# A change to a kernel

A Trainium2 kernel in Tile for eight cores. Each change is traced through the code before it is run; then its result is given, and at the end why.

## The inputs

From the reference program:

~~~python
D_MODEL = 2048
BATCH = 1
SEQ = 256
DEPTH = 1
SSD_WIDTH = D_MODEL
SSD_HEADDIM = 64
SSD_HEADS = SSD_WIDTH // SSD_HEADDIM
SSD_GROUPS = 4
SSD_STATE = 128
SSD_CONV_K = 3
SSD_CHUNK = 128
SC_WIDTH = D_MODEL
SC_GROUPS = 32
SC_CONV_K = 3
MIX_WIDTH = SSD_WIDTH + SC_WIDTH
XBC_WIDTH = SSD_WIDTH + 2 * SSD_GROUPS * SSD_STATE
IN_COLS = SSD_WIDTH + XBC_WIDTH + 2 * SSD_HEADS + 3 * SC_WIDTH
PEER_HEADS = 8
N_KEYS = 128
N_EXPERTS = N_KEYS * N_KEYS
PEER_TOPK = 16
D_QUERY = 512
PEER_TOKEN_BLOCK = 128
DEEPNORM_ALPHA = (2.0 * DEPTH) ** 0.25
DEEPNORM_BETA = (8.0 * DEPTH) ** -0.25
NORM_EPS = 1e-5
DT_MIN = 0.001
DT_MAX = 0.1
A_MIN = 1.0
A_MAX = 16.0
kernel_name = 'hymba_bissd_shortconv_peer_deepnorm_adaln'
_drawn_inputs = setup_float32
def setup_float32(seed: int = 0) -> dict:
    key = jax.random.key(0)
    ks = jax.random.split(key, 24)
    f32 = jnp.float32
    L = DEPTH
    def nrm(k, shape, std):
        return jax.random.normal(k, shape, f32) * std
    def dt_bias(k):
        dt = jnp.exp(jax.random.uniform(k, (L, SSD_HEADS), f32, math.log(DT_MIN), math.log(DT_MAX)))
        return dt + jnp.log(-jnp.expm1(-dt))
    return {
        'x': nrm(ks[0], (BATCH, SEQ, D_MODEL), 1.0),
        'c': nrm(ks[1], (BATCH, D_MODEL), 1.0),
        'w_ada': nrm(ks[2], (L, D_MODEL, 6 * D_MODEL), D_MODEL ** -0.5),
        'b_ada': nrm(ks[3], (L, 6 * D_MODEL), 0.01),
        'w_in': nrm(ks[4], (L, D_MODEL, IN_COLS), D_MODEL ** -0.5),
        'conv_ssd_w': nrm(ks[5], (L, SSD_CONV_K, XBC_WIDTH), SSD_CONV_K ** -0.5),
        'conv_ssd_b': nrm(ks[6], (L, XBC_WIDTH), 0.01),
        'dt_bias_f': dt_bias(ks[7]),
        'dt_bias_b': dt_bias(ks[8]),
        'a_log_f': jnp.log(jax.random.uniform(ks[9], (L, SSD_HEADS), f32, A_MIN, A_MAX)),
        'a_log_b': jnp.log(jax.random.uniform(ks[10], (L, SSD_HEADS), f32, A_MIN, A_MAX)),
        'd_skip': 1.0 + nrm(ks[11], (L, SSD_HEADS), 0.02),
        'ssd_norm_g': 1.0 + nrm(ks[12], (L, SSD_WIDTH), 0.02),
        'short_conv_w': nrm(ks[13], (L, SC_CONV_K, SC_WIDTH), SC_CONV_K ** -0.5),
        'sc_norm_g': 1.0 + nrm(ks[14], (L, SC_WIDTH), 0.02),
        'w_out': nrm(ks[15], (L, MIX_WIDTH, D_MODEL), DEEPNORM_BETA * MIX_WIDTH ** -0.5),
        'ln1_g': 1.0 + nrm(ks[16], (L, D_MODEL), 0.02),
        'ln1_b': nrm(ks[17], (L, D_MODEL), 0.01),
        'w_query': nrm(ks[18], (L, D_MODEL, PEER_HEADS * D_QUERY), D_MODEL ** -0.5),
        'sub_keys': nrm(ks[19], (L, PEER_HEADS, 2, N_KEYS, D_QUERY // 2), (D_QUERY // 2) ** -0.5),
        'expert_u': nrm(ks[20], (L, N_EXPERTS, D_MODEL), D_MODEL ** -0.5),
        'expert_v': nrm(ks[21], (L, N_EXPERTS, D_MODEL), DEEPNORM_BETA),
        'ln2_g': 1.0 + nrm(ks[22], (L, D_MODEL), 0.02),
        'ln2_b': nrm(ks[23], (L, D_MODEL), 0.01),
    }
def setup_float32(seed=0):
    import zlib
    import numpy as np
    out = dict(_drawn_inputs(seed))
    spreads = {}
    factors = {'conv_ssd_b': 6.164,
     'd_skip': 19.173,
     'ssd_norm_g': 3.68,
     'sc_norm_g': 3.991,
     'ln2_g': 7.794,
     'ln2_b': 16.216,
     'ln1_b': 2.725}
    for name, (base, spread) in spreads.items():
        noise = np.random.default_rng([zlib.crc32(name.encode()), seed]).standard_normal(out[name].shape)
        drawn = base * np.exp(spread * noise) if base else spread * noise
        out[name] = jnp.asarray(drawn.astype(out[name].dtype))
    for name, factor in factors.items():
        out[name] = (out[name] * factor).astype(out[name].dtype)
    return out
def setup_inputs():
    return {k: jnp.asarray(v).astype(jnp.bfloat16) for k, v in setup_float32(0).items()}
~~~

## The kernel

This version passes the check below. Parts that the changes do not touch are left out, as marked.

~~~python
import concourse.bass as bass
from concourse import mybir
from concourse.masks import make_identity
F32 = mybir.dt.float32
BF = mybir.dt.bfloat16
U32 = mybir.dt.uint32
ALU = mybir.AluOpType
ACT = mybir.ActivationFunctionType
AX = mybir.AxisListType
GROUPS = [list(range(8))]
NST = 7
ALPHA = 2.0 ** 0.25
EPS = 1e-5
O_XBC, O_DT, O_GB, O_GC, O_V = 2048, 5120, 5184, 7232, 9280
def input_shard_spec():
    m = ("core_a", "core_b", "hbm")
    return {
        "w_query": (None, None, m),
        "sub_keys": (None, m, None, None, None),
        "expert_u": (None, m, None),
        "expert_v": (None, m, None),
    }
def kernel(tc, ins, outs):
    _body(tc, ins, outs)
def _body(tc, ins, outs, dbg=None):
    nc = tc.nc
    V, S, G, T, SY = nc.vector, nc.scalar, nc.gpsimd, nc.tensor, nc.sync
    def dump(name, ap):
        if dbg and name in dbg:
            SY.dma_start(out=dbg[name][:], in_=ap)
    loads = []
    DEPTH = 3
    def after(i, j):
        tc.add_manual_dep(
            i.ins,
            j.ins.name,
            mybir.DependencyInfo(mybir.DependencyClass.Sync, mybir.DependencyReason.DATA),
            reason="bounded load queue",
        )
    def load(out, in_, gate=None):
        i = SY.dma_start(out=out, in_=in_)
        if gate is not None:
            after(i, gate)
        if len(loads) >= DEPTH:
            after(i, loads[-DEPTH])
        loads.append(i)
        return i
    def bc(ap, axis, shape):
        return ap.unsqueeze(axis).to_broadcast(shape)
    def gather(out_ap, in_ap, pattern, kind="repeat"):
        with tc.collective(replica_groups=GROUPS, shared_outs=[out_ap], sems=1) as cc:
            (recv,) = cc.sems
            inc = cc.remote_dma_broadcast_einops(out_ap, in_ap, remote_sem=recv, **{kind: pattern})
            cc.wait_inc(recv, inc, acquire=[out_ap])
    class Gathers:
        def __init__(self, *outs_):
            self.outs = outs_
        def __enter__(self):
            self.cm = tc.collective(replica_groups=GROUPS, shared_outs=list(self.outs), sems=len(self.outs))
            self.cc = self.cm.__enter__()
            self.incs = {}
            return self
        def send(self, n, in_ap, pattern, kind="repeat"):
            self.incs[n] = self.cc.remote_dma_broadcast_einops(self.outs[n], in_ap, remote_sem=self.cc.sems[n], **{kind: pattern})
        def __exit__(self, *exc):
            if exc[0] is None:
                for n in range(len(self.outs)):
                    self.cc.wait_inc(self.cc.sems[n], self.incs[n], acquire=[self.outs[n]])
            return self.cm.__exit__(*exc)
    from contextlib import ExitStack
    es = ExitStack()
    with es:
# ... lines 73 to 75 left out
        s8 = pool("s8", 5)
# ... lines 77 to 79 left out
        tmp = eg.__enter__()
        def w8(name):
            return wp.tile([128, 16, 256], BF, name=name, tag="w8")
        def big(name, shape=(128, 8, 512)):
            return s8.tile(list(shape), BF, name=name, tag="s8")
        def mm(shape=(128, 512), dt=F32):
            return ps.tile(list(shape), dt, name="mm", tag="mm", bufs=4)
        def kload(t, src, gate=None):
            for h in range(2):
                g = gate[h] if isinstance(gate, tuple) else gate
                load(t[:, h * 8 : h * 8 + 8, :], src[h * 1024 : h * 1024 + 1024, :].rearrange("(k p) c -> p k c", p=128), g)
        def trp(shape, dt=BF):
            return ps.tile(list(shape), dt, name="tr", tag="tr", bufs=2)
        def sml(shape, dt=F32):
            return ps.tile(list(shape), dt, name="sm", tag="sm", bufs=2)
        crow = cst.tile([16, 128], BF, name="crow")
# ... lines 96 to 100 left out
        brow = cst.tile([6, 256], BF, name="brow")
        SY.dma_start(out=brow[:], in_=ins["b_ada"][0].rearrange("(m c) -> m c", m=6)[:, bass.ds(pid * 256, 256)])
        def ada(m, gate=None):
            t = w8(f"wa{m}")
            kload(t, ins["w_ada"][0][:, bass.ds(pid * 256 + m * 2048, 256)], gate)
            return t
# ... lines 107 to 110 left out
        idf = cst.tile([128, 128], F32, name="idf")
        make_identity(nc, idf[:])
        idb = cst.tile([128, 128], BF, name="idb")
        V.tensor_copy(idb[:], idf[:])
        S.preload_act_table_set("natural_log_exp_and_others")
        vec = cst.tile([13, 256], BF, name="vec")
        rowt = cst.tile([1, 32], BF, name="rowt")
        lrow = cst.tile([32, 256], BF, name="lrow")
        wdt = cst.tile([128, 16, 8], BF, name="wdt")
# ... lines 120 to 122 left out
        def gl(out, in_):
            small.append(G.dma_start(out=out, in_=in_))
# ... lines 125 to 133 left out
        tri = cst.tile([128, 2, 128], BF, name="tri")
# ... lines 135 to 138 left out
        dm = cst.tile([128, 2, 128], BF, name="dm")
        V.tensor_scalar(dm[:], tri[:], -1.0, 1.0, ALU.mult, ALU.add)
        sel = cst.tile([24, 8], BF, name="sel")
        self_ = cst.tile([24, 8], F32, name="self_")
        V.tensor_tensor(self_[:], idf[0:24, 0:8], idf[0:24, 8:16], ALU.add)
        V.tensor_tensor(sel[:], self_[:], idf[0:24, 16:24], ALU.add)
        idbig = cst.tile([128, 128], BF, name="idbig")
        V.tensor_scalar(idbig[:], idf[:], 1.0e30, None, ALU.mult)
        onesb = cst.tile([128, 128], BF, name="onesb")
        V.memset(onesb[:], 1.0)
        onesm = cst.tile([128, 128], BF, name="onesm")
        V.memset(onesm[:], 1.0 / 2048)
        onesn = cst.tile([128, 1], BF, name="onesn")
        V.memset(onesn[:], -1.0 / 2048)
        blk = cst.tile([128, 128], BF, name="blk")
# ... lines 154 to 156 left out
        epsc = cst.tile([128, 3], F32, name="epsc")
        for n, e in enumerate((512 * EPS, 64 * EPS, EPS)):
            V.memset(epsc[:, n : n + 1], e)
        def rsqrt(out, in_, n):
            S.activation(out, in_, ACT.Ln, bias=epsc[:, n : n + 1])
            S.activation(out, out, ACT.Exp, scale=-0.5)
        E = mybir.EngineType
        es.enter_context(tc.manual_schedule(engines={E.PE, E.Activation, E.DVE}))
        pc = trp([128, 16])
        T.transpose(pc[:], crow[:], idb[0:16, 0:16])
        ce = cst.tile([128, 16], F32, name="ce")
        cs = cst.tile([128, 16], F32, name="cs")
# ... lines 169 to 171 left out
        cd = cst.tile([128, 16], F32, name="cd")
        V.tensor_scalar(cd[:], ce[:], 1.0, None, ALU.add)
        V.reciprocal(cd[:], cd[:])
        cg = cst.tile([128, 16], F32, name="cg")
        V.tensor_scalar(cg[:], cs[:], 0.0, None, ALU.is_ge)
        cn = cst.tile([128, 16], F32, name="cn")
        V.tensor_scalar(cn[:], cg[:], -1.0, 1.0, ALU.mult, ALU.add)
        V.tensor_tensor(ce[:], ce[:], cn[:], ALU.mult)
        V.tensor_tensor(ce[:], ce[:], cg[:], ALU.add)
        V.tensor_tensor(ce[:], ce[:], cd[:], ALU.mult)
        V.tensor_tensor(cs[:], cs[:], ce[:], ALU.mult)
        sc2 = cst.tile([128, 16, 2], BF, name="sc2")
        V.tensor_copy(sc2[:, :, 0], cs[:])
        V.tensor_tensor(sc2[:, :, 1], cs[:], sc2[:, :, 0], ALU.subtract)
        bT = cst.tile([128, 6, 2], F32, name="bT")
        pv = trp([128, 2, 6])
        for ct in range(2):
            T.transpose(pv[:, ct, :], brow[:, ct * 128 : ct * 128 + 128], idb[0:6, 0:6])
        V.tensor_copy(bT[:].rearrange("p m c -> p c m"), pv[:])
        def modcol(m, out):
            p = sml([128, 2, 2])
            for ct in range(2):
                for k in range(16):
                    T.matmul(p[:, ct, :], wa[m][:, k, ct * 128 : ct * 128 + 128], sc2[:, k, :], start=k == 0, stop=k == 15)
            t = cst.tile([128, 2], F32, name=f"modt{m}")
            V.tensor_reduce(t[:], p[:], AX.X, ALU.add)
            return V.scalar_tensor_tensor(out, t[:], 1.0 if m in (1, 4) else 0.0, bT[:, m, :], ALU.add, ALU.add)
        xT = big("xT", (128, 16, 256))
        def x_tr(t):
            for a8 in range(2):
                p = trp([128, 8, 128])
                for a in range(8):
                    T.transpose(p[:, a, :], x_sb[:, t, (a8 * 8 + a) * 128 : (a8 * 8 + a + 1) * 128], idb[:])
                (V.tensor_copy if a8 else S.copy)(xT[:, a8 * 8 : a8 * 8 + 8, t * 128 : t * 128 + 128], p[:])
        def warm(n):
            p = mm()
            for _ in range(n):
                T.matmul(p[:], idb[:], wa[1][:, 0:2, :].rearrange("p a b -> p (a b)"), start=True, stop=True)
        x_tr(0)
        m1 = cst.tile([128, 2, 2], F32, name="m1")
        modcol(1, m1[:, 0, :])
        gate1 = modcol(0, m1[:, 1, :])
        e1 = cst.tile([128, 8, 4], F32, name="e1")
        gather(e1[:], m1[:].rearrange("p a b -> p (a b)"), "R p f -> S p R f")
# ... lines 216 to 218 left out
        key = cst.tile([128, 2, 256], BF, name="key")
        for n, k in enumerate(("ln1_g", "ln1_b", "ln2_g", "ln2_b")):
            gl(lrow[8 * n : 8 * n + 8, :], ins[k][0].rearrange("(r c) -> r c", c=256))
        gl(key[:], ins["sub_keys"][0, 0].rearrange("j k d -> k j d"))
        for i in small[5:]:
            after(i, gate1)
        def win(name, pieces, gate=None):
            t = w8(name)
            if len(pieces) == 1:
                kload(t, ins["w_in"][0][:, bass.ds(pieces[0][0], 256)], gate)
                return t
            o = 0
            for off, n in pieces:
                load(t[:, :, o : o + n], ins["w_in"][0][:, bass.ds(off, n)].rearrange("(k p) c -> p k c", p=128), gate)
                o += n
            return t
# ... lines 235 to 244 left out
        for a in range(16):
# ... lines 246 to 248 left out
            else:
                V.tensor_scalar(hT[:, a, :], xT[:, a, :], e1[:, R, ct : ct + 1], e1[:, R, 2 + ct : 3 + ct], ALU.mult, ALU.add)
        dump("hT", hT[:])
        xown = cst.tile([128, 16, 32], F32, name="xown")
        V.tensor_scalar(xown[:], xT[:, :, bass.ds(pid * 32, 32)], ALPHA, None, ALU.mult)
        vT = cst.tile([128, 2, 19], F32, name="vT")
        pv = trp([128, 2, 20])
        T.transpose(pv[:, 0, 0:13], vec[:, 0:128], idb[0:13, 0:13])
        T.transpose(pv[:, 1, 0:9], vec[0:9, 128:256], idb[0:9, 0:9])
        V.tensor_copy(vT[:, 0, 6:19], pv[:, 0, 0:13])
        V.tensor_copy(vT[:, 1, 6:15], pv[:, 1, 0:9])
        V.tensor_scalar(vT[:, :, 6:10], vT[:, :, 6:10], 0.5, None, ALU.mult)
        V.tensor_scalar(vT[:, 0, 15:19], vT[:, 0, 15:19], 0.5, None, ALU.mult)
        gsc = cst.tile([128, 2, 2], F32, name="gsc")
        V.tensor_scalar(gsc[:, 0, :], vT[:, :, 10], 512.0 ** 0.5, None, ALU.mult)
        V.tensor_scalar(gsc[:, 1, :], vT[:, :, 14], 8.0, None, ALU.mult)
        vc = lambda row, c: vT[:, c, row : row + 1]
        def proj(w, c0, n=128):
            p = mm((128, 256))
            for k in range(16):
                T.matmul(p[0:n, :], w[:, k, c0 : c0 + n], hT[:, k, :], start=k == 0, stop=k == 15)
            return p
        def silu(out, src, scale=1.0):
            e = tmp.tile([128, 256], F32, name="sil", tag="sil")
            S.activation(e[:], src, ACT.Tanh, scale=scale)
            return V.scalar_tensor_tensor(out, e[:], 1.0, src, ALU.add, ALU.mult)
        def conv(acc, src, w):
            V.scalar_tensor_tensor(acc[:, 1:256], src[:, 0:255], w[0], acc[:, 1:256], ALU.mult, ALU.add)
            V.scalar_tensor_tensor(acc[:, 0:255], src[:, 1:256], w[2], acc[:, 0:255], ALU.mult, ALU.add)
        pxs = [mm((128, 256)) for _ in range(2)]
        for k in range(16):
            for c in range(2):
                T.matmul(pxs[c][:], w_xs[:, k, c * 128 : c * 128 + 128], hT[:, k, :], start=k == 0, stop=k == 15)
        pdt = sml([128, 2, 8])
        for t in range(2):
            for k in range(16):
                T.matmul(pdt[:, t, :], hT[:, k, t * 128 : t * 128 + 128], wdt[:, k, :], start=k == 0, stop=False)
            T.matmul(pdt[:, t, :], onesb[0:1, :], rowt[:, 0:8], start=False, stop=True)
        pr = sml([128, 20])
        T.matmul(pr[:], onesb[0:1, :], rowt[:, 0:20], start=True, stop=True)
        dexp = cst.tile([1, 256], BF, name="dexp")
        V.tensor_copy(dexp[:].rearrange("o (h q) -> o h q", q=64), rowt[:, 16:20].unsqueeze(2).to_broadcast([1, 4, 64]))
        pd = trp([128, 2], F32)
        for ct in range(2):
            T.matmul(pd[:, ct : ct + 1], dexp[:, ct * 128 : ct * 128 + 128], onesb[0:1, 0:1], start=True, stop=True)
        xsa = []
        for c in range(2):
            acc = tmp.tile([128, 256], F32, name="acc", bufs=3)
# ... lines 297 to 299 left out
        apos = tmp.tile([128, 8], F32, name="apos", bufs=1)
        S.activation(apos[:], pr[:, 8:16], ACT.Exp)
        dcol = cst.tile([128, 2], F32, name="dcol")
        V.tensor_copy(dcol[:], pd[:])
        dt = tmp.tile([128, 2, 8], F32, name="dt", bufs=1)
        dta = tmp.tile([128, 2, 8], F32, name="dta", bufs=1)
        S.activation(dta[:], pdt[:], ACT.Abs)
        S.activation(dta[:], dta[:], ACT.Exp, scale=-1.0)
        S.activation(dta[:], dta[:], ACT.Ln, bias=1.0)
        V.scalar_tensor_tensor(dt[:], pdt[:], 0.0, dta[:], ALU.max, ALU.add)
        adt = tmp.tile([128, 2, 8], F32, name="adt", bufs=1)
        V.tensor_tensor(adt[:], dt[:], bc(apos[:], 1, [128, 2, 8]), ALU.mult)
        adh = tmp.tile([128, 2, 2, 8], BF, name="adh", bufs=1)
        V.tensor_copy(adh[:, 0], adt[:])
# ... lines 314 to 318 left out
        acc = tmp.tile([128, 256], F32, name="acc", bufs=3)
        S.activation(acc[:], p[:], ACT.Identity, scale=vc(16, 0), bias=vc(18, 0))
        conv(acc, p, [vc(15 + j, 0) for j in range(3)])
        bco = tmp.tile([128, 256], BF, name="bco", bufs=1)
# ... lines 323 to 335 left out
        xsf = tmp.tile([128, 2, 256], F32, name="xsf", bufs=1)
        xsb = tmp.tile([128, 2, 256], BF, name="xsb", bufs=1)
        for c in range(2):
            silu(xsf[:, c, :], xsa[c][:])
            S.copy(xsb[:, c, :], xsf[:, c, :])
        sz = tmp.tile([128, 2, 256], F32, name="sz", bufs=1)
        pz = [proj(w_z, c * 128) for c in range(2)]
        pcum = sml([128, 2, 8])
        for e in range(2):
            for m, o, i, c0 in ((mU, 0, 0, 0), (onesb[:], 1, 0, 0), (mU, 1, 1, 0), (mL, 1, 1, 4), (onesb[:], 0, 1, 4), (mL, 0, 0, 4)):
                T.matmul(
                    pcum[:, o, c0 : c0 + 4], m, adh[:, e, i, c0 : c0 + 4],
                    start=e == 0 and o == 0 and c0 == 0, stop=e == 1, skip_group_check=True,
                )
        cum = tmp.tile([128, 2, 8], F32, name="cum", bufs=1)
        cur = tmp.tile([128, 2, 8], F32, name="cur", bufs=1)
        cup = tmp.tile([128, 2, 3, 8], BF, name="cup", bufs=1)
        V.tensor_copy(cur[:], pcum[:])
        V.tensor_tensor(cum[:], cur[:], dta[:], ALU.add)
        for n in range(3):
            V.tensor_copy(cup[:, :, n, :], cur[:])
# ... lines 357 to 360 left out
        xsT = tmp.tile([128, 2, 256], BF, name="xsT", bufs=1)
        p = trp([128, 2, 256])
        for i in range(2):
            for c in range(2):
                T.transpose(p[:, i, c * 128 : c * 128 + 128], xsb[:, c, i * 128 : i * 128 + 128], idb[:])
        S.copy(xsT[:], p[:])
        pct = trp([24, 256])
        for i in range(2):
            T.transpose(pct[:, i * 128 : i * 128 + 128], cup[:, i].rearrange("p n q -> p (n q)"), idb[:])
        cumT = tmp.tile([24, 256], BF, name="cumT", bufs=1)
        S.copy(cumT[:], pct[:])
        bcs = []
        for i in range(2):
            o = tmp.tile([128, 256], BF, name=f"bc{i}", bufs=1)
            V.tensor_copy(o[:].unsqueeze(1), bcall[:, bass.ds(grp + 4 * i, 1), :])
            bcs.append(o)
        gs = tmp.tile([128, 2, 256], F32, name="gs", bufs=1)
        ysc = tmp.tile([128, 2, 256], F32, name="ysc", bufs=1)
        sca = tmp.tile([128, 2, 256], F32, name="sca", bufs=1)
        sq = tmp.tile([128, 2, 256], BF, name="sq", bufs=1)
        def do_gc(c):
            p = proj(w_gc, c * 128)
            S.copy(gs[:, c, :], p[:])
        def do_v(c):
            p = proj(w_v, c * 128)
            u = tmp.tile([128, 256], F32, name="u", bufs=1)
            V.tensor_tensor(u[:], p[:], gs[:, c, :], ALU.mult)
            S.activation(sca[:, c, :], u[:], ACT.Identity, scale=vc(12, c))
            conv(sca[:, c, :], u, [vc(11 + j, c) for j in range(3)])
        def do_gb(c):
            p = proj(w_gb, c * 128)
            V.tensor_tensor(ysc[:, c, :], sca[:, c, :], p[:], ALU.mult)
            S.activation(sq[:, c, :], ysc[:, c, :], ACT.Square)
        yg = tmp.tile([128, 2, 256], F32, name="yg", bufs=1)
        ysq = tmp.tile([128, 2, 256], BF, name="ysq", bufs=1)
        pys = [ps.tile([128, 256], F32, name="py", tag="tr", bufs=2) for _ in range(2)]
        cbm = tmp.tile([128, 2, 384], F32, name="cbm", bufs=1)
        BLK = ([(0, 256, 0, 0), (256, 384, 1, 128)], [(128, 384, 1, 0), (0, 128, 0, 0)])
        def decay(h, d):
            q = 4 * d + h
            pb = mm((128, 384))
            sq_ = sel[:, q : q + 1].to_broadcast([24, 128])
            for lo, hi, l in ((0, 256, 0), (256, 384, 128)) if d == 0 else ((0, 128, 0), (128, 384, 0)):
                T.matmul(pb[:, lo:hi], sq_, cumT[:, l : l + hi - lo], start=lo == 0, stop=False, skip_group_check=True)
            for b, lo in enumerate((0, 256)):
                T.matmul(pb[:, lo : lo + 128], idbig[:], dm[:, d, :], start=False, stop=b == 1, skip_group_check=True)
            L = tmp.tile([128, 384], F32, name="L", bufs=3)
            for a, b, i, l in BLK[d]:
                S.activation(L[:, a:b], pb[:, a:b], ACT.Exp, scale=-1.0, bias=cum[:, i, q : q + 1])
            return L
        def weigh(L, d):
            mt = tmp.tile([128, 384], BF, name="mt", bufs=3)
            V.tensor_tensor(mt[:], L[:], cbm[:, d, :], ALU.mult)
            return mt
        def accum(h, d, mt):
            c, hh = h // 2, h % 2
            for k, (a, b, i, l) in enumerate(BLK[d]):
                T.matmul(
                    pys[c][hh * 64 : hh * 64 + 64, l : l + b - a],
                    xsT[:, i, h * 64 : h * 64 + 64],
                    mt[:, a:b],
                    start=d == 0 and k == 0,
                    stop=d == 1 and k == 1,
                    skip_group_check=True,
                )
        m3 = cst.tile([128, 2], F32, name="m3")
        e3 = cst.tile([128, 8, 2], F32, name="e3")
        work = ((do_gc, 1), (do_v, 0), (do_v, 1), (do_gb, 0))
        for h in range(4):
            Ls = [decay(h, d) for d in range(2)]
            if h == 0:
                do_gc(0)
                pcb = mm((128, 2, 256))
                for i in range(2):
                    T.matmul(pcb[:, i, :], bcs[0][:, i * 128 : i * 128 + 128], bcs[1][:], start=True, stop=True)
                S.copy(cbm[:, 0, 0:256], pcb[:, 0, :])
                V.tensor_copy(cbm[:, 1, 128:384], pcb[:, 1, :])
                S.copy(cbm[:, 0, 256:384], pcb[:, 1, 128:256])
                V.tensor_copy(cbm[:, 1, 0:128], pcb[:, 0, 0:128])
            mts = [weigh(Ls[d], d) for d in range(2)]
# ... lines 441 to 444 left out
            if h == 1:
                modcol(2, m3[:])
                gather(e3[:], m3[:], "R p f -> S p R f")
            if h % 2:
                c = h // 2
                yv = tmp.tile([128, 256], F32, name="yv")
                V.scalar_tensor_tensor(yv[:], xsf[:, c, :], dcol[:, c : c + 1], pys[c][:], ALU.mult, ALU.add)
                V.scalar_tensor_tensor(yg[:, c, :], yv[:], 0.5, sz[:, c, :], ALU.mult, ALU.mult)
                S.activation(ysq[:, c, :], yg[:, c, :], ACT.Square)
        S.preload_act_table_set("natural_log_exp_and_others")
        ev = lambda c: V.tensor_copy if c == "V" else S.copy
        ut, us_, utp = {}, {}, {}
        def u_load(ii, gate=None):
            us_[ii] = st.tile([128, 2048], BF, name="us", tag="st")
            load(us_[ii][:], ins["expert_u"][0][ii * 128 : ii * 128 + 128, :], gate)
        def u_trp(ii):
            utp[ii] = [trp([128, 8, 128]) for _ in range(2)]
            for hf in range(2):
                for a in range(8):
                    T.transpose(utp[ii][hf][:, a, :], us_[ii][:, (hf * 8 + a) * 128 : (hf * 8 + a + 1) * 128], idb[:])
        def u_ev(ii, engs, halves=(0, 1)):
            if ii % 2 == 0 and 0 in halves:
                ut[ii // 2] = wp.tile([128, 2, 16, 128], BF, name=f"ut{ii // 2}", tag="w8")
            for hf in halves:
                ev(engs[hf])(ut[ii // 2][:, ii % 2, hf * 8 : hf * 8 + 8, :], utp[ii][hf][:])
        def u_tr(ii, engs):
            u_trp(ii)
            u_ev(ii, engs)
        ups = {}
        def u_gelu(ii):
            S.activation(act[:, ii, :], ups[ii][:], ACT.Gelu)
        def u_mm(ii, gelu=True):
            p = ups[ii] = mm((128, 256))
            for a in range(16):
                T.matmul(p[:], ut[ii // 2][:, ii % 2, a, :], h2v(a), start=a == 0, stop=a == 15)
            if gelu:
                u_gelu(ii)
        yn = tmp.tile([128, 4, 256], BF, name="yn", bufs=1)
# ... lines 483 to 486 left out
        m2 = cst.tile([128, 2], F32, name="m2")
# ... lines 488 to 493 left out
        def wq_load(j, gate=None):
            wq.append(w8(f"wq{j}"))
            kload(wq[j], ins["w_query"][0][:, j * 256 : j * 256 + 256], gate)
        wq_load(0)
        for ii in range(2, 5):
            u_load(ii)
        e2 = cst.tile([128, 8, 2], F32, name="e2")
        gather(e2[:], m2[:], "R p f -> S p R f")
        do_gb(1)
        kT = cst.tile([128, 4, 128], BF, name="kT")
        p = trp([128, 4, 128])
        for n in range(4):
            T.transpose(p[:, n, :], key[:, n // 2, (n % 2) * 128 : (n % 2) * 128 + 128], idb[:])
        V.tensor_copy(kT[:], p[:])
        lT = cst.tile([128, 4, 16], F32, name="lT")
        ln = lambda n: lT[:, n, :]
        pl = sml([128, 2, 32], BF)
        for ct in range(2):
            T.transpose(pl[:, ct, :], lrow[:, ct * 128 : ct * 128 + 128], idb[0:32, 0:32])
        ssp = cst.tile([128, 2], F32, name="ssp")
        V.tensor_reduce(ssp[:], e2[:, bass.ds(grp * 2, 2), :].rearrange("p r t -> p t r"), AX.X, ALU.add)
        rs = cst.tile([128, 2], F32, name="rs")
        rsqrt(rs[:], ssp[:], 0)
        pq = mm((128, 512))
        for c in range(2):
            T.matmul(pq[:, c * 256 : c * 256 + 256], blk[:], sq[:, c, :], start=True, stop=True)
        rq = tmp.tile([128, 512], F32, name="rq", bufs=1)
        rsqrt(rq[:], pq[:], 1)
        u_trp(0)
        prs = mm((128, 256))
        for t in range(2):
            T.matmul(prs[:, t * 128 : t * 128 + 128], rs[:, t : t + 1].to_broadcast([128, 128]), idf[:], start=True, stop=True)
        for c in range(2):
            V.scalar_tensor_tensor(yn[:, c, :], yg[:, c, :], gsc[:, 0, c : c + 1], prs[:], ALU.mult, ALU.mult)
# ... lines 528 to 531 left out
        ga = cst.tile([128, 32], F32, name="ga")
        V.tensor_scalar(ga[:].rearrange("p (n a) -> p n a", n=2), lT[:, 0:2, :], ALPHA, None, ALU.mult)
        u_ev(0, "VS")
        dump("yn", yn[:])
        m4 = cst.tile([128, 2, 2], F32, name="m4")
        e4 = cst.tile([128, 8, 4], F32, name="e4")
# ... lines 538 to 540 left out
        def wo_mm(h, a, ks):
            if (h, a) not in wops:
                wops[h, a] = mm((128, 128))
            for k in ks:
                y = yn[:, k, :].rearrange("p (s h t) -> p h s t", s=8, h=2)[:, h]
                T.matmul(wops[h, a][:], wo[a // 8][:, k, (a % 8) * 128 : (a % 8) * 128 + 128], y, start=k == 0, stop=k == 3)
        def wo_out(h, a):
            g1c = e3[:, a // 2, a % 2 : a % 2 + 1]
            o = sm_[:, h, :, a, :]
            pv_ = wops[h, a][:].rearrange("p (s t) -> p s t", s=8)
            if a % 2:
                return V.tensor_scalar(o, pv_, g1c, None, ALU.mult)
            return S.activation(o, pv_, ACT.Copy, scale=g1c)
        modcol(4, m4[:, 0, :])
        for a in range(3):
            wo_mm(0, a, (0, 1))
        with Gathers(rm[:, 0], e4[:]) as gx:
            for a in range(16):
                wo_mm(0, a, (2, 3) if a < 3 else (0, 1, 2, 3))
                gate_a = wo_out(0, a)
                if a == 7:
                    modcol(3, m4[:, 1, :])
                    gx.send(1, m4[:].rearrange("p a b -> p (a b)"), "R p f -> S p R f")
            gx.send(0, sm_[:, 0].rearrange("p s a t -> p s (a t)"), "R p S f -> S p R f", "rearrange")
        wq_load(1, gate_a)
        u_load(5)
        eg.__exit__(None, None, None)
        tmp = es.enter_context(tc.sbuf_pool(name="late", bufs=2, reuse_waits="tile"))
        io32 = tmp.tile([128, 128, 16], BF, name="io32", tag="io32", bufs=1)
        G.iota(io32[:], pattern=[[1, 128], [0, 16]], base=0, channel_multiplier=0, allow_small_or_imprecise_dtypes=True)
        v16 = lambda ap: ap.rearrange("p (r c) -> p r c", c=2)
        mod4 = lambda n: e4[:, :, 2 * n : 2 * n + 2]
        g2_ = cst.tile([128, 16], F32, name="g2_")
        b2_ = cst.tile([128, 16], F32, name="b2_")
        act = big("act", (128, 16, 256))
        v1 = tmp.tile([128, 2, 16, 16], F32, name="l1v", tag="lnv", bufs=1)
        vb1 = tmp.tile([128, 2, 16, 32], BF, name="l1vb", tag="lnvb", bufs=2)
        mr1 = tmp.tile([128, 2, 2, 16], F32, name="l1mr", bufs=1)
        hm = tmp.tile([128, 2, 16, 16], BF, name="hm", bufs=1)
        h2 = big("h2", (128, 16, 256))
        h2h = lambda h: h2[:, 8 * h : 8 * h + 8, :]
        h2v = lambda a: h2[:, :, a * 16 : a * 16 + 16]
        B16 = [128, 16, 16]
        psums, pst1 = {}, {}
        def ln1_sum(h):
            psums[h] = mm((128, 256))
            for R in range(8):
                T.matmul(psums[h][:], idb[:], rm[:, h, R, :], start=R == 0, stop=R == 7)
        def ln1_put(h):
            V.tensor_tensor(v1[:, h], xown[:, :, h * 16 : h * 16 + 16], psums[h][:].rearrange("p (a t) -> p a t", a=16), ALU.add)
            S.activation(vb1[:, h, :, 16:32], v1[:, h], ACT.Square)
            V.tensor_copy(vb1[:, h, :, 0:16], v1[:, h])
        def ln1_stat(h):
            pst1[h] = sml([128, 32])
            for a in range(16):
                T.matmul(pst1[h][:], onesm[:], vb1[:, h, a, :], start=a == 0, stop=a == 15)
        def ln1_out(h):
            p, mu, r = pst1[h], mr1[:, h, 0, :], mr1[:, h, 1, :]
            V.tensor_copy(mu, p[:, 0:16])
            V.tensor_tensor(r, mu, mu, ALU.mult)
            V.tensor_tensor(r, p[:, 16:32], r, ALU.subtract)
            rsqrt(r, r, 2)
            ht = tmp.tile(B16, F32, name="ht", tag="cand")
            V.tensor_tensor(v1[:, h], v1[:, h], bc(mu, 1, B16), ALU.subtract)
            V.tensor_tensor(ht[:], v1[:, h], bc(g2_[:], 2, B16), ALU.mult)
            V.tensor_tensor(ht[:], ht[:], bc(r, 1, B16), ALU.mult)
            i = V.tensor_tensor(hm[:, h], ht[:], bc(b2_[:], 2, B16), ALU.add)
            gather(h2h(h), hm[:, h].rearrange("p a t -> p (a t)"), "R p f -> S p R f")
            return i
        for a in range(16):
            wo_mm(1, a, (0, 1, 2, 3))
            gate_b = wo_out(1, a)
            if a == 11:
                ln1_sum(0)
            if a == 13:
                ln1_put(0)
                V.tensor_tensor(v16(g2_[:]), v16(ln(0)), mod4(0), ALU.mult)
                V.tensor_tensor(v16(b2_[:]), v16(ln(1)), mod4(0), ALU.mult)
                V.tensor_tensor(v16(b2_[:]), v16(b2_[:]), mod4(1), ALU.add)
        gather(rm[:, 1], sm_[:, 1].rearrange("p s a t -> p s (a t)"), "R p S f -> S p R f", "rearrange")
        ln1_stat(0)
        u_trp(1)
        ln1_out(0)
        u_ev(1, "SV")
        ln1_sum(1)
        ln1_put(1)
        u_trp(2)
        ln1_stat(1)
        ln1_out(1)
        u_ev(2, "SV")
        x1a = tmp.tile([128, 2, 16, 16], F32, name="x1a", bufs=1)
        def residual():
            for h in range(2):
                V.tensor_tensor(x1a[:, h], v1[:, h], bc(mr1[:, h, 1, :], 1, B16), ALU.mult)
                V.tensor_tensor(x1a[:, h], x1a[:, h], bc(ga[:, 0:16], 2, B16), ALU.mult)
                V.tensor_tensor(x1a[:, h], x1a[:, h], bc(ga[:, 16:32], 2, B16), ALU.add)
        qh = tmp.tile([128, 4, 256], BF, name="qh", bufs=1)
        ql = tmp.tile([128, 4, 256], BF, name="ql", bufs=1)
        scT = tmp.tile([128, 512], F32, name="scT", tag="scT", bufs=1)[:].rearrange("p (j t) -> p j t", j=2)
        scs = []
        cols = lambda h: slice(h * 128, h * 128 + 128)
        def query(h, i):
            p = mm((128, 128))
            for a in range(16):
                g = T.matmul(p[:], wq[i // 2][:, a, (i % 2) * 128 : (i % 2) * 128 + 128], h2h(h)[:, :, a * 16 : a * 16 + 16], start=a == 0, stop=a == 15)
                if i == 0 and a == 0:
                    for ii in range(7, 13) if h else (6,):
                        u_load(ii, g)
            S.copy(qh[:, i, cols(h)], p[:])
            V.tensor_tensor(ql[:, i, cols(h)], p[:], qh[:, i, cols(h)], ALU.subtract)
        def score(h, j):
            p = mm((128, 128))
            for n in range(4):
                i = 2 * j + n % 2
                T.matmul(p[:], kT[:, i, :], (ql if n // 2 else qh)[:, i, cols(h)], start=n == 0, stop=n == 3)
            (S.copy if h else V.tensor_copy)(scT[:, j, cols(h)], p[:])
        def scores(h):
            p = mm((128, 256))
            for j in range(2):
                T.transpose(p[:, j * 128 : j * 128 + 128], scT[:, j, cols(h)], idf[:])
            sc = tmp.tile([128, 2, 128], F32, name="sc")
            S.copy(sc[:], p[:].rearrange("p (j k) -> p j k", j=2))
            scs.append(sc)
        rt = tmp.tile([16, 8, 3, 32], BF, name="rt", bufs=1)
        resbs = []
        ges = []
        def topk(tt):
            sc = scs[tt]
            tv = tmp.tile([128, 2, 16], F32, name="tv")
            ti = tmp.tile([128, 2, 16], U32, name="ti")
# ... lines 671 to 681 left out
            tif = tmp.tile([128, 2, 16], BF, name="tif")
            V.tensor_copy(tif[:], ti[:])
            cand = tmp.tile([128, 16, 16], F32, name="cand")
            V.tensor_tensor(cand[:], bc(tv[:, 0, :], 2, [128, 16, 16]), bc(tv[:, 1, :], 1, [128, 16, 16]), ALU.add)
            yield
            cf = cand[:].rearrange("p a b -> p (a b)")
            sv = tmp.tile([128, 16], F32, name="sv")
            si = tmp.tile([128, 16], U32, name="si")
            nm = tmp.tile([128, 2], F32, name="nm")
# ... lines 691 to 702 left out
            ab = tmp.tile([128, 2, 16], U32, name="ab")
# ... lines 704 to 706 left out
            abf = tmp.tile([128, 2, 16], BF, name="abf")
            V.tensor_copy(abf[:], ab[:])
            yield
            eq = tmp.tile([128, 2, 16, 16], BF, name="eq")
            res = tmp.tile([128, 2, 16], F32, name="res")
            for j in range(2):
                V.tensor_tensor(eq[:, j], bc(abf[:, j, :], 1, [128, 16, 16]), io32[:, 0:16, 0:16], ALU.is_equal)
            yield
            V.tensor_tensor(eq[:], eq[:], bc(tif[:], 3, [128, 2, 16, 16]), ALU.mult)
            yield
            V.tensor_reduce(res[:], eq[:].rearrange("p j n k -> p j k n"), AX.X, ALU.add)
            resb = tmp.tile([128, 3, 16], BF, name="resb")
            resbs.append(resb)
            yield
            V.tensor_copy(resb[:, 0:2, :], res[:])
            yield
        def adv(g, n):
            for _ in range(n):
                next(g, None)
        query(0, 0)
        query(0, 1)
        u_trp(3)
        u_ev(3, "SV")
        query(0, 2)
        score(0, 0)
        query(0, 3)
        u_trp(4)
        score(0, 1)
        u_ev(4, "SS", (0,))
        query(1, 0)
        scores(0)
        u_ev(4, "SS", (1,))
        tk0 = topk(0)
        adv(tk0, 1)
        query(1, 1)
        u_trp(5)
        u_ev(5, "SS", (0,))
        adv(tk0, 2)
        query(1, 2)
        u_ev(5, "SS", (1,))
        score(1, 0)
        adv(tk0, 2)
        query(1, 3)
        adv(tk0, 2)
        score(1, 1)
# ... lines 752 to 756 left out
        for _ in range(20):
            adv(tk0, 1)
            adv(tk1, 1)
        def unit(n, between=None):
            k = n + 5
            if k < 16:
                u_tr(k, "SS" if k < 9 else "VS")
                if k + NST < 16:
                    u_load(k + NST)
            if between:
                between()
            if n:
                u_mm(n)
        def weights():
            for tt in range(2):
                sv, nm = ges[tt]
                ge = tmp.tile([128, 16], F32, name="ge")
                S.activation(ge[:], sv[:], ACT.Exp, bias=nm[:, 0:1], accum_out=nm[:, 1:2])
                V.reciprocal(nm[:, 1:2], nm[:, 1:2])
                V.tensor_scalar(resbs[tt][:, 2, :], ge[:], nm[:, 1:2], None, ALU.mult)
        unit(1)
        unit(2, weights)
        def routes():
            for tt in range(2):
                p = sml([16, 3, 128], BF)
                for n in range(3):
                    T.transpose(p[:, n, :], resbs[tt][:, n, :], idb[:])
                V.tensor_copy(rt[:, :, :, tt * 16 : tt * 16 + 16], p[:].rearrange("k n (s q) -> k s n q", s=8))
        unit(3, routes)
        rr = tmp.tile([128, 96], BF, name="rr", bufs=1)
        gather(rr[:], rt[:].rearrange("k s n t -> k s (n t)"), "R k S f -> S (R k) f", "rearrange")
        wa[5] = ada(5)
        m5 = cst.tile([128, 2], F32, name="m5")
        e5 = cst.tile([128, 8, 2], F32, name="e5")
        unit(4, lambda: modcol(5, m5[:]))
        gather(e5[:], m5[:], "R p f -> S p R f")
        gs_ = big("gsend", (128, 8, 16, 32))
        os_ = {}
        def onehots(t8):
            o1 = tmp.tile([128, 128, 8], BF, name="o1")
            o2 = tmp.tile([128, 128, 8], BF, name="o2")
            row = lambda n: bc(rr[:, 32 * n + t8 * 8 : 32 * n + t8 * 8 + 8], 1, [128, 128, 8])
            i = V.tensor_tensor(o2[:], io32[:, :, 0:8], row(1), ALU.is_equal)
            V.tensor_tensor(o1[:], io32[:, :, 0:8], row(0), ALU.is_equal)
            V.tensor_tensor(o1[:], o1[:], row(2), ALU.mult)
            os_[t8] = o1, o2
            return i
        unit(5)
        gate_v = onehots(0)
        for t8 in range(4):
            o1, o2 = os_[t8]
            for t4 in range(2):
                t0 = t8 * 8 + t4 * 4
                p = mm((128, 4, 128))
                for n in range(4):
                    T.matmul(p[:, n, :], o2[:, :, t4 * 4 + n], o1[:, :, t4 * 4 + n], start=True, stop=True)
                S.copy(gs_[:, :, :, t0 : t0 + 4], p[:].rearrange("p n (s i) -> p s i n", s=8))
            if t8 == 3:
                gr = big("grecv", (128, 8, 16, 32))
                gather(gr[:].rearrange("p r i t -> p r (i t)"), gs_[:].rearrange("p s i t -> p s (i t)"), "R p S f -> S p R f", "rearrange")
            else:
                onehots(t8 + 1)
            unit(6 + t8)
        residual()
        def gated(ii):
            o = act[:, ii, :].rearrange("p (h r t) -> p h r t", h=2, r=8)
            return V.tensor_tensor(o, o, gr[:, :, ii, :].rearrange("p r (h t) -> p h r t", h=2), ALU.mult)
        nx = 0
        for ii in range(10, 16):
            unit(ii)
            if ii >= 12:
                while nx < ii:
                    i = gated(nx)
                    if nx == 0:
                        gate_g = i
                    nx += 1
        gbB = tmp.tile([128, 2, 256], BF, name="gbB", tag="io32", bufs=1)
        gB, bB = gbB[:, 0], gbB[:, 1]
        p = mm()
        rsel = tmp.tile([32, 2, 16, 8], BF, name="rsel", tag="eq")
        for n in range(2):
            V.tensor_copy(rsel[:, n], bc(idb[0:32, 16 + 8 * n : 24 + 8 * n], 1, [32, 16, 8]))
            T.matmul(p[:, n * 256 : n * 256 + 256], rsel[:, n].rearrange("k t a -> k (t a)"), lrow[:], start=True, stop=True)
        S.copy(gbB[:].rearrange("p a b -> p (a b)"), p[:])
        gated(15)
        dump("W", act[:])
        S.preload_act_table_set("natural_log_exp_and_others")
        fs = big("fs", (128, 4, 1024))
        fr = big("fr", (128, 4, 1024))
        v2 = tmp.tile([128, 2, 16, 16], F32, name="l2v", tag="lnv", bufs=1)
        vg = tmp.tile([128, 512], F32, name="vg", tag="scT", bufs=1)[:].rearrange("p (h b t a) -> p h b t a", h=2, b=2, a=8)
        vt = {}
        for n in range(8):
            vt[n] = w8(f"vt{n}")
            kload(vt[n], ins["expert_v"][0][:, n * 256 : n * 256 + 256], {0: gate_v, 4: gate_g}.get(n))
        class Piece:
            def __init__(self, tile, off, blks, hs):
                self.blks, self.hs = blks, hs
                self.X, self.H = 2 * len(blks), len(hs)
                w = self.H * self.X * 16
                self.w = w
                self.src = fs[:, tile, off : off + 8 * w].rearrange("p (s f) -> p s f", s=8)
                self.dst = fr[:, tile, off : off + 8 * w].rearrange("p (s f) -> p s f", s=8)
                self.vb = {}
# ... lines 861 to 875 left out
            def collect(self):
                X, H, h0, a0, v0 = self.X, self.H, self.hs[0], 2 * self.blks[0], self.blks[0]
                p9 = mm((128, self.w))
                for R in range(8):
                    g9 = T.matmul(p9[:], idb[:], self.dst[:, R, :], start=R == 0, stop=R == 7)
                V.tensor_tensor(v2[:, h0 : h0 + H, a0 : a0 + X, :], x1a[:, h0 : h0 + H, a0 : a0 + X, :], p9[:].rearrange("p (h x t) -> p h x t", h=H, x=X), ALU.add)
                for h in self.hs:
                    vb = self.vb[h] = tmp.tile([128, X, 2, 16, 8], BF, name="l2vb", tag="lnvb", bufs=2)
                    v = v2[:, h, a0 : a0 + X, :]
                    rp = bc(v, 3, [128, X, 16, 8])
                    S.activation(vb[:, :, 1], rp, ACT.Square)
                    V.tensor_copy(vb[:, :, 0], rp)
                for h in self.hs:
                    v = v2[:, h, a0 : a0 + X, :].rearrange("p (a b) t -> p a b t", b=2)
                    g = ln(2)[:, a0 : a0 + X].rearrange("p (a b) -> p a b", b=2).unsqueeze(3).to_broadcast([128, X // 2, 2, 16])
                    V.tensor_tensor(vg[:, h, :, :, v0 : v0 + X // 2].rearrange("p b t a -> p a b t"), v, g, ALU.mult)
                return g9
            def stat(self):
                for h in self.hs:
                    for x in range(self.X):
                        for k in range(2):
                            T.matmul(
                                pst[:, 2 * h + k : 2 * h + k + 1],
                                self.vb[h][:, x, k].rearrange("p a t -> p (a t)"),
                                onesm[:, 0:1] if k else onesn[:],
                                start=self.blks[0] == 0 and h == 0 and x == 0 and k == 0,
                                stop=self.blks[-1] == 7 and x == self.X - 1,
                                skip_group_check=True,
                            )
        pst = sml([128, 4])
# ... lines 906 to 908 left out
        def vblock(n, piece):
            for dd in range(2):
                p = mm((128, 128 * piece.H))
                c0 = 128 * piece.hs[0]
                for ii in range(16):
                    T.matmul(p[:], vt[n][:, ii, dd * 128 : dd * 128 + 128], act[:, ii, c0 : c0 + 128 * piece.H], start=ii == 0, stop=ii == 15)
                piece.put(n, dd, p)
        def send(piece):
            gather(piece.dst, piece.src, "R p S f -> S p R f", "rearrange")
        oa = big("oall", (128, 2, 8, 256))
        ov = outs[0][0].rearrange("(r h t) (a f) -> h (t a) r f", r=8, h=2, a=8)
        om = tmp.tile([128, 2, 256], BF, name="om", bufs=1)
        pTs = {}
        def turn(h):
            pTs[h] = trp([128, 2, 128], F32)
            for b in range(2):
                T.transpose(pTs[h][:, b, :], vg[:, h, b].rearrange("p t a -> p (t a)"), idf[:])
        def ln2_out(h):
            mr = tmp.tile([128, 4], F32, name="mr")
            r = mr[:, 2:3]
            V.tensor_copy(mr[:, 0:2], pst[:, 2 * h : 2 * h + 2])
            V.scalar_tensor_tensor(r, mr[:, 0:1], mr[:, 0:1], mr[:, 1:2], ALU.mult, ALU.subtract)
            S.activation(r, r, ACT.Ln, bias=epsc[:, 2:3], scale=-1.0)
            S.activation(r, r, ACT.Exp, scale=-0.5)
            tb = tmp.tile([128, 256], F32, name="tb", tag="cand")
            V.scalar_tensor_tensor(tb[:], gB, mr[:, 0:1], pTs[h][:].rearrange("p b d -> p (b d)"), ALU.mult, ALU.add)
            V.scalar_tensor_tensor(om[:, h], tb[:], r, bB, ALU.mult, ALU.add)
        def store(h, engines, gate=None):
            for n, e in enumerate(engines):
                k = 8 // len(engines)
                i = e.dma_start(out=ov[h][:, n * k : n * k + k], in_=oa[:, h, n * k : n * k + k])
                if gate is not None:
                    after(i, gate)
# ... lines 942 to 984 left out
~~~

## The check

Each version is built for the chip and then run in the instruction-level simulator with its race detector on. The run must end, and the outputs must be finite and agree with the reference within bounds. A version can fail by a data race, a semaphore race, a deadlock, NaN or inf, wrong values, a read of memory that it has not written, or a refusal by the build. The simulator fills memory that was never written with NaN and refuses most reads of bytes that still belong to an earlier tile. Tile gives a tile its slot at its first write; tiles of one tag take their slots in the order in which the code first writes them, while other ready work may be reordered; a deadlock over slots is found when the kernel is built. The race detector takes semaphore waits and drains, with what follows from them, as order. Queue order serves between TensorE's matmuls and transposes, except in the row-tile case below; on another engine it does not order a compute instruction's write after an earlier compute instruction's read, whatever the distance. It also counts as data races, when nothing orders them, two engines on one PSUM bank and 32-partition quadrant, reads included; two matmuls from different row tiles of one tiling mode into one bank and quadrant; and two Pool instructions in which different Q7 cores both read or both write the same 16 partitions, the cores being counted from each operand's start partition. A wait on an engine's compute instruction covers its earlier compute instructions. Most reads of SBUF or PSUM bytes last written under another tensor's name are refused, padding included.

## Change 1, to the kernel above

~~~diff
--- before.py
+++ after.py
@@ -610,15 +610,16 @@
         for a in range(16):
             wo_mm(1, a, (0, 1, 2, 3))
             gate_b = wo_out(1, a)
+            if a == 10:
+                ln1_sum(0)
             if a == 11:
-                ln1_sum(0)
-            if a == 13:
                 ln1_put(0)
-                V.tensor_tensor(v16(g2_[:]), v16(ln(0)), mod4(0), ALU.mult)
-                V.tensor_tensor(v16(b2_[:]), v16(ln(1)), mod4(0), ALU.mult)
-                V.tensor_tensor(v16(b2_[:]), v16(b2_[:]), mod4(1), ALU.add)
+            if a == 14:
+                ln1_stat(0)
+        V.tensor_tensor(v16(g2_[:]), v16(ln(0)), mod4(0), ALU.mult)
+        V.tensor_tensor(v16(b2_[:]), v16(ln(1)), mod4(0), ALU.mult)
+        V.tensor_tensor(v16(b2_[:]), v16(b2_[:]), mod4(1), ALU.add)
         gather(rm[:, 1], sm_[:, 1].rearrange("p s a t -> p s (a t)"), "R p S f -> S p R f", "rearrange")
-        ln1_stat(0)
         u_trp(1)
         ln1_out(0)
         u_ev(1, "SV")
@@ -627,7 +628,7 @@
         u_trp(2)
         ln1_stat(1)
         ln1_out(1)
-        u_ev(2, "SV")
+        u_ev(2, "SS", (0,))
         x1a = tmp.tile([128, 2, 16, 16], F32, name="x1a", bufs=1)
         def residual():
             for h in range(2):
@@ -725,9 +726,10 @@
                 next(g, None)
         query(0, 0)
         query(0, 1)
+        u_ev(2, "SS", (1,))
+        query(0, 2)
         u_trp(3)
         u_ev(3, "SV")
-        query(0, 2)
         score(0, 0)
         query(0, 3)
         u_trp(4)
@@ -782,13 +784,15 @@
                 for n in range(3):
                     T.transpose(p[:, n, :], resbs[tt][:, n, :], idb[:])
                 V.tensor_copy(rt[:, :, :, tt * 16 : tt * 16 + 16], p[:].rearrange("k n (s q) -> k s n q", s=8))
-        unit(3, routes)
+        unit(3)
+        unit(4)
+        routes()
         rr = tmp.tile([128, 96], BF, name="rr", bufs=1)
         gather(rr[:], rt[:].rearrange("k s n t -> k s (n t)"), "R k S f -> S (R k) f", "rearrange")
         wa[5] = ada(5)
         m5 = cst.tile([128, 2], F32, name="m5")
         e5 = cst.tile([128, 8, 2], F32, name="e5")
-        unit(4, lambda: modcol(5, m5[:]))
+        unit(5, lambda: modcol(5, m5[:]))
         gather(e5[:], m5[:], "R p f -> S p R f")
         gs_ = big("gsend", (128, 8, 16, 32))
         os_ = {}
@@ -801,7 +805,7 @@
             V.tensor_tensor(o1[:], o1[:], row(2), ALU.mult)
             os_[t8] = o1, o2
             return i
-        unit(5)
+        unit(6)
         gate_v = onehots(0)
         for t8 in range(4):
             o1, o2 = os_[t8]
@@ -816,28 +820,30 @@
                 gather(gr[:].rearrange("p r i t -> p r (i t)"), gs_[:].rearrange("p s i t -> p s (i t)"), "R p S f -> S p R f", "rearrange")
             else:
                 onehots(t8 + 1)
-            unit(6 + t8)
+            unit(7 + t8)
         residual()
         def gated(ii):
             o = act[:, ii, :].rearrange("p (h r t) -> p h r t", h=2, r=8)
             return V.tensor_tensor(o, o, gr[:, :, ii, :].rearrange("p r (h t) -> p h r t", h=2), ALU.mult)
+        gbB = tmp.tile([128, 2, 256], BF, name="gbB", tag="io32", bufs=1)
+        gB, bB = gbB[:, 0], gbB[:, 1]
+        rsel = tmp.tile([32, 2, 16, 8], BF, name="rsel", tag="eq")
+        for n in range(2):
+            V.tensor_copy(rsel[:, n], bc(idb[0:32, 16 + 8 * n : 24 + 8 * n], 1, [32, 16, 8]))
         nx = 0
-        for ii in range(10, 16):
+        for ii in range(11, 16):
             unit(ii)
-            if ii >= 12:
+            if ii == 12:
+                p = mm()
+                for n in range(2):
+                    T.matmul(p[:, n * 256 : n * 256 + 256], rsel[:, n].rearrange("k t a -> k (t a)"), lrow[:], start=True, stop=True)
+                S.copy(gbB[:].rearrange("p a b -> p (a b)"), p[:])
+            if ii >= 13:
                 while nx < ii:
                     i = gated(nx)
                     if nx == 0:
                         gate_g = i
                     nx += 1
-        gbB = tmp.tile([128, 2, 256], BF, name="gbB", tag="io32", bufs=1)
-        gB, bB = gbB[:, 0], gbB[:, 1]
-        p = mm()
-        rsel = tmp.tile([32, 2, 16, 8], BF, name="rsel", tag="eq")
-        for n in range(2):
-            V.tensor_copy(rsel[:, n], bc(idb[0:32, 16 + 8 * n : 24 + 8 * n], 1, [32, 16, 8]))
-            T.matmul(p[:, n * 256 : n * 256 + 256], rsel[:, n].rearrange("k t a -> k (t a)"), lrow[:], start=True, stop=True)
-        S.copy(gbB[:].rearrange("p a b -> p (a b)"), p[:])
         gated(15)
         dump("W", act[:])
         S.preload_act_table_set("natural_log_exp_and_others")
~~~

### Trace

1. Hunks in order.
 (a) wo loop, h=1: `ln1_sum(0)` moves from a=11 to a=10, `ln1_put(0)` from 13 to 11, `ln1_stat(0)` enters at a=14. The three `g2_`/`b2_` operations move behind the loop. Touched: tag mm (4 banks), tag sm (2), `v1`, `vb1`.
 (b) `u_ev(2, ...)` is split: half 0 at the old place, half 1 after `query(0, 1)`, both on ScalarE. `query(0, 2)` now precedes `u_trp(3)`. Touched: tag tr (2 banks), `ut[1]` in w8.
 (c) `routes` leaves unit 3 and runs after unit 4; `modcol(5)` moves into unit 5. Touched: tag sm, `rt`, `rr`, `wa[5]`.
 (d) Units shift by one: `unit(6)`, `unit(7 + t8)`, tail 11 to 15.
 (e) `gbB` and `rsel` are declared before the tail, the two matmuls and the copy run at ii=12, and gating starts at ii=13.

2. Does the mm rotation hold in the wo loop? Banks in code order are wops 9, wops 10, psums[0], wops 11, then 12, 13, 14. The tile for 12 can take the bank of 9 and 13 that of 10. Tile 14 may need the bank of psums[0], whose only reader is the first `V.tensor_tensor` of `ln1_put(0)` at a=11. That instruction follows `wo_out(1,11)` on VectorE and needs only `xown` and psums[0]. No reader sits behind the tile that wants its bank.

3. Can `ln1_stat(0)` at a=14 stall TensorE for ever? It needs `vb1[:, 0]`: columns 16:32 from `S.activation(..., ACT.Square)` and 0:16 from `V.tensor_copy`, both traced at a=11. ScalarE before that point has even-a `wo_out` calls up to a=10, fed by matmuls earlier than a=14. VectorE has `wo_out(1,11)`. `rm[:, 0]` was sent inside `with Gathers(...)` from h=0 results, before this loop. All sources are earlier than the wait.

4. A subtler cycle: `v1` and `vb1` are in the "late" pool, opened after `eg.__exit__`, with `reuse_waits="tile"`, while `yn` of the closed pool is still read by `wo_mm(1, 15)`. If `v1` or `vb1` lay on `yn`, VectorE would wait for `wo_mm(1, 15)`, which is queued behind `ln1_stat(0)`. Do they overlap? Late tiles ahead of the end of `vb1`: `io32` 128·16·2 = 4096 bytes, `v1` 2·16·16·4 = 2048, `vb1` 2·16·32·2 = 2048 twice, about 10 KiB. Printed early tiles declared ahead of `yn` include `sil` 2048, `acc` 3072, `xsf`, `sz`, `gs`, `ysc`, `sca`, `yg` at 2048 each, `cbm` 3072, `L` 4608 and `mt` 2304: well above 25 KiB. If both pools fill upward from one base, `yn` lies far past `vb1`. The pool lines and the placement rule are not printed, so this remains a small residual risk, not a finding.

5. The sm banks: after `modcol(4)` and `modcol(3)` come pst1[0] and pst1[1]. `modcol(3)` is reduced on VectorE in the h=0 loop, before its send. pst1[0] is read in `ln1_out(0)`, pst1[1] in `ln1_out(1)`. Two banks suffice.

6. Who writes `g2_` and `b2_` before the first read? The three VectorE operations now stand after the loop, and `ht` in `ln1_out(0)` reads them later on VectorE. `e4` was gathered in the Gathers block. The Trainium skill's VectorE page warns that queue order and DRAIN do not secure a same-engine read-after-write; here Tile's dependency tracking supplies the semaphore. The read order is intact.

7. Split of `u_ev(2)`: with halves (0,), the test `ii % 2 == 0 and 0 in halves` creates `ut[1]`; with (1,) it does not, so half 1 lands in the same tile. Between the two, are there requests for tag tr? `query(0,0)` and `query(0,1)` use only mm. The next is `u_trp(3)`, after both evacuations. `u_ev(3)` then fills `ut[1][:, 1]`. The unit-2 and unit-3 matmuls read `ut[1]` much later. `score(0,0)` needs `qh`/`ql` for i=0,1 only, already made. The split is consistent.

8. `routes` after unit 4: `resbs[tt][:, 2, :]` is written by `weights` in unit 2, and columns 0:2 by the topk generators (partly left out). The two sm tiles are copied to `rt` by VectorE, then `modcol(5)` takes one: same tag order as before. `gather(rr)` still follows `rt`, and `onehots(0)`, the first reader of `rr`, is after unit 6. Pool sees rr, e5, gr in the old order on every core.

9. Order in w8: unit 3 writes `ut[4]` (k=8), unit 4 fills its second half (k=9), then `ada(5)`, then unit 5 writes `ut[5]` (k=10). The old order was also ut4, wa5, ut5. The difference is that `u_tr(10)` now precedes `modcol(5)`, so `wa[5]` is still live when `ut[5]` is first written. After u_mm(4), live are ut2, ut3, ut4, wa5 and ut5, five tiles. The query phase already held wq0, wq1, ut0, ut1 and ut2 together, five as well. A slot exists.

10. Load queue: `u_load(k + NST)` runs for k=6,7,8, giving 13, 14, 15 in units 1 to 3, before `ada(5)`. `u_load(15)` needs a slot freed by `u_trp(8)` in unit 3. The chain of three loads closes on nothing later than itself.

11. Unit coverage: 1, 2, 3, 4, 5, 6, then 7, 8, 9, 10, then 11 to 15. Each once. k=15 is met at unit 10, and unit 15 reads `ut[7]`, filled at units 9 and 10.

12. Gating: at ii=13 the loop runs nx = 0 to 12, at 14 it runs 13, at 15 it runs 14; `gated(15)` follows. At ii=13, act[12] was written by unit 12's Gelu. `gate_g` is set at nx=0 before the vt loads use it. VectorE's wait on `gr` blocks no TensorE operand, since units 11 to 15 have no `u_tr`.

13. `gbB` shares the single io32 slot. Its first write is `S.copy` at ii=12; the last io32 read is `onehots(3)` at t8=2, earlier in the code and not waiting on ScalarE's copy. `rsel` takes an "eq" slot (512 of 1024 bytes) after both topk generators finished. VectorE writes all of `rsel` on 32 partitions before the ii=12 matmuls; `lrow` has all four groups of 8 rows loaded. The two matmuls put 256 fp32 columns each in one bank; the second `start` clears bits, not data (the Trainium skill's PSUM page), and neither half accumulates further. ScalarE reads PSUM and writes SBUF, which is legal.

14. Weighing: no printed line yields a cycle, stale read or altered value. The riskiest new access is `ln1_stat(0)` at a=14 waiting on `vb1`; its producers at a=11 close it, with step 4's unseen placement as the remainder. If it failed, the likeliest form would be a deadlock there. The forecast is a pass.

Verdict before the run: it passes the check (chance of passing: 86 in 100).

### Result

The version deadlocked.

~~~text
concourse.bass_interp.DeadlockException: Deadlock detected!
Core 0, ins I-1175, BassTilePoolBoundary (release boundary of pool early) from kernel.py::567 deadlocked waiting for instruction I-1309, InstMatmult from kernel.py::546 to complete in instruction I-1175
Core 0, ins I-1175, BassTilePoolBoundary (release boundary of pool early) from kernel.py::567 deadlocked waiting for instruction I-1310, InstMatmult from kernel.py::546 to complete in instruction I-1175
Core 0, ins I-1175, BassTilePoolBoundary (release boundary of pool early) from kernel.py::567 deadlocked waiting for instruction I-3272, BassTileRelease from test.py::541 to start in instruction I-1175
Core 0, ins I-1176, BassTilePoolBoundary (alloc boundary of pool late) from kernel.py::568 deadlocked waiting for instruction I-1175, BassTilePoolBoundary (release boundary of pool early) from kernel.py::567 to start in instruction I-1176
Core 0, ins I-1180, InstIota from kernel.py::570 deadlocked waiting for instruction I-1176, BassTilePoolBoundary (alloc boundary of pool late) from kernel.py::568 to complete in instruction I-1180
Core 0, ins I-1270, InstTensorTensor from kernel.py::590 deadlocked waiting for instruction I-1176, BassTilePoolBoundary (alloc boundary of pool late) from kernel.py::568 to complete in instruction I-1270
Core 0, ins I-1271, InstActivation fro
~~~

## Trying a fix

I-1270, TensorTensor at line 590, is in `ln1_put`; it waits for `late`'s boundary I-1176, which waits for `early`'s release I-1175, and that for matmuls I-1309 and I-1310 of `wo_mm`. These likely belong to a=15, reading `yn`. The list is cut at an activation. `ln1_stat(0)` at a=14 puts TensorE behind `vb1`, hence behind `wo_mm(1, 15)`. Step 4 weighed address overlap, but the boundary waits anyway. `ln1_put(0)` at a=11 is a second fault: psums[0] keeps one mm bank, three serve 12, 13, 14, and their `wo_out` calls queue behind the put, so 15 has none. While `v1` and `vb1` stay in `late`, the repair must place the statistics after the last `wo_mm` and the put at a=13, where `wo_out` 11 to 13 precede it.

~~~diff
--- before.py
+++ after.py
@@ -613,12 +613,11 @@
             if a == 10:
                 ln1_sum(0)
-            if a == 11:
+            if a == 13:
                 ln1_put(0)
-            if a == 14:
-                ln1_stat(0)
         V.tensor_tensor(v16(g2_[:]), v16(ln(0)), mod4(0), ALU.mult)
         V.tensor_tensor(v16(b2_[:]), v16(ln(1)), mod4(0), ALU.mult)
         V.tensor_tensor(v16(b2_[:]), v16(b2_[:]), mod4(1), ALU.add)
         gather(rm[:, 1], sm_[:, 1].rearrange("p s a t -> p s (a t)"), "R p S f -> S p R f", "rearrange")
+        ln1_stat(0)
         u_trp(1)
         ln1_out(0)
~~~

All `wo_mm` matmuls can now finish while `ln1_put(0)` waits for the pool boundary: tiles 14 and 15 find banks freed by `wo_out` 11 and 12, and `ln1_stat(0)` follows them. `ln1_sum(0)` stays at a=10, one tile earlier than in the passing kernel, so the choice of banks shifts. The later shift of units needs five live w8 tiles, as the query phase did. A pass is likely. Chance of passing: 82 in 100.

The patched version passed the check.

The run confirms that restoring the put to a=13 and the statistics to after the loop clears the deadlock; it cures the fault for the check and was not run on a chip. Neither move was tested alone. It gives up those two early placements of hunk (a). The cause's "must place … the put at a=13" is too strong: at a=12, by count, `wo_out` 11 and 12 precede it and three banks serve wops 13, 14 and 15.

## Why change 1 failed

The deciding rule comes from the message: closing "early" is one boundary that waits for the pool's readers, and no "late" tile can be written before it, whichever bytes that tile takes. Under `manual_schedule`, nothing that depends on such a write may then stand before the last of those readers on its engine, and no PSUM tile that a reader needs may wait for a release queued behind the write. In the earlier kernel the put came after `wo_out(1, 13)`, so wops 12 and 13 could be freed, and `ln1_stat(0)` stood behind the loop.

On a chip. The build stops while the instructions are being ordered, so no program exists and nothing reaches a chip.

The trace in hindsight. Step 4 named the right wait and dropped it: "If both pools fill upward from one base, `yn` lies far past `vb1`". It assumed that a "late" tile waits only for the "early" tiles whose bytes it reuses, perhaps from `reuse_waits="tile"`, which no printed line explains and which the message shows did not lift the boundary.

Step 2 said the put's reader "needs only `xown` and psums[0]". It also writes `v1`. With that write held, `psums[0]` and wops 12 to 15 number five for `bufs=4`, so "No reader sits behind the tile that wants its bank" was false too.

Step 3's "All sources are earlier than the wait" listed the data sources and omitted the pool boundary. Step 14 rested on these three.

To carry over. When work that writes a newly opened pool's tiles moves ahead of the last uses of the pool just closed, reads or writes, treat the pool boundary as waiting for all those uses. Then check that no engine in manual order, and no PSUM slot, must pass the moved work before they run.
